# A change to a kernel

A Trainium2 kernel in Tile. Each change is traced through the code before it is run; then its result is given, and at the end why.

## The inputs

From the reference program:

~~~python
D_MODEL = 1024
BATCH = 1
SEQ = 512
DEPTH = 1
PLE_DIM = 256
D_FF = 2816
C_CONV = D_MODEL
CONV_WIDTH = 31
HEAD_DIM = 128
HEADS_PER_GROUP = 4
GROUPS = ((128, 1), (512, 4), (2048, 16))
N_GROUPS = len(GROUPS)
N_HEADS = HEADS_PER_GROUP * N_GROUPS
ATTN_W = N_HEADS * HEAD_DIM
ATTN_OUT_W = HEADS_PER_GROUP * HEAD_DIM
Q_BLOCK = 128
ROPE_THETA = 10000.0
EPS = 1e-6
NEG = -1e30
IN_SPLITS = (2 * C_CONV, ATTN_W, ATTN_W, ATTN_W, 2 * D_MODEL)
IN_W = sum(IN_SPLITS)
kernel_name = "hybrid_gated_conv_dilated_attn_block"
_drawn_inputs = setup_inputs
def setup_inputs(seed: int = 0) -> dict:
    key = jax.random.key(seed)
    ks = iter(jax.random.split(key, 32))
    f32 = jnp.float32
    def w(shape, fan_in, scale=1.0):
        return jax.random.normal(next(ks), shape, f32) * (scale * fan_in ** -0.5)
    def gain(shape):
        return 1.0 + 0.02 * jax.random.normal(next(ks), shape, f32)
    def bias(shape):
        return 0.02 * jax.random.normal(next(ks), shape, f32)
    x = jax.random.normal(next(ks), (BATCH, SEQ, D_MODEL), f32)
    p = jax.random.normal(next(ks), (DEPTH, BATCH, SEQ, PLE_DIM), f32)
    positions = jnp.broadcast_to(jnp.arange(SEQ, dtype=jnp.int32)[None], (BATCH, SEQ))
    L = DEPTH
    return {
        "x": x, "p": p, "positions": positions,
        "g_ffn1": gain((L, D_MODEL)),
        "w_ffn1_gate": w((L, D_MODEL, D_FF), D_MODEL),
        "w_ffn1_up": w((L, D_MODEL, D_FF), D_MODEL),
        "w_ffn1_down": w((L, D_FF, D_MODEL), D_FF),
        "g_mix": gain((L, D_MODEL)),
        "w_in": w((L, D_MODEL, IN_W), D_MODEL),
        "w_dw": w((L, CONV_WIDTH, C_CONV), CONV_WIDTH),
        "b_dw": bias((L, C_CONV)),
        "g_conv_ln": gain((L, C_CONV)),
        "b_conv_ln": bias((L, C_CONV)),
        "w_conv_out": w((L, C_CONV, D_MODEL), C_CONV),
        "w_attn_out": w((L, ATTN_OUT_W, D_MODEL), ATTN_OUT_W),
        "w_mix_out": w((L, D_MODEL, D_MODEL), D_MODEL),
        "g_ffn2": gain((L, D_MODEL)),
        "w_ffn2_gate": w((L, D_MODEL, D_FF), D_MODEL),
        "w_ffn2_up": w((L, D_MODEL, D_FF), D_MODEL),
        "w_ffn2_down": w((L, D_FF, D_MODEL), D_FF),
        "g_ple": gain((L, D_MODEL)),
        "w_ple_gate": w((L, D_MODEL, D_MODEL), D_MODEL),
        "w_ple_proj": w((L, PLE_DIM, D_MODEL), PLE_DIM),
        "g_final": gain((D_MODEL,)),
    }
def setup_inputs(seed=0):
    import zlib
    import numpy as np
    out = dict(_drawn_inputs(seed))
    spreads = {}
    factors = {'g_ffn1': 6.951,
     'g_mix': 7.745,
     'b_dw': 39.76,
     'g_conv_ln': 190.581,
     'b_conv_ln': 184.285,
     'g_ffn2': 29.745,
     'g_ple': 200.0,
     'g_final': 22.633,
     'w_ple_gate': 17.519,
     'p': 3.375,
     'w_ple_proj': 3.372}
    for name, (base, spread) in spreads.items():
        noise = np.random.default_rng([zlib.crc32(name.encode()), seed]).standard_normal(out[name].shape)
        drawn = base * np.exp(spread * noise) if base else spread * noise
        out[name] = __import__('jax').numpy.asarray(drawn.astype(out[name].dtype))
    for name, factor in factors.items():
        out[name] = (out[name] * factor).astype(out[name].dtype)
    return out
~~~

## The kernel

This version passes the check below. Parts that the changes do not touch are left out, as marked.

~~~python
import math
from contextlib import ExitStack
import numpy as np
import concourse.bass as bass
import concourse.tile as tile
from concourse import mybir
from concourse._compat import with_exitstack
F32 = mybir.dt.float32
F32R = mybir.dt.float32r
I32 = mybir.dt.int32
AF = mybir.ActivationFunctionType
OP = mybir.AluOpType
AX = mybir.AxisListType
PSUM = bass.MemoryType.PSUM
P = 128
S = 512
D = 1024
DF = 2816
KD = D // P
KF = DF // P
NB = S // P
# ... lines 22 to 33 left out
NT = 61
SLAB = 1024
NW = 16
RAW = 4
AHEAD = 2
N_NORM = {"1": ((0, 1, 2), (0, 1, 7)), "2": ((0, 0, 6), (0, 1, 3))}
# ... lines 40 to 57 stand in the diff
N_V0, N_V = 4, 1
N_TURN = 6
N_SOON = 2
N_GATE = 6
N_WARM = 10
def _pieces():
    rest, out = 2.0 * math.pi, []
    for _ in range(4):
        e = math.floor(math.log2(rest)) - 11
        p = math.floor(rest / 2.0 ** e) * 2.0 ** e
        out.append(p)
        rest -= p
# ... lines 70 to 82 stand in the diff
    out += ffn_order("1")
    for c in range(KD):
        out += [("win", 8 + c), ("win", c)]
    for s in range(NSLOT):
        out += [("v0", s)]
        for g in range(NG):
            out += [("win", 16 + 4 * g + s), ("win", 28 + 4 * g + s)]
        out += [("v", s, j) for j in range(2)]
    out += [("win", 48 + m) for m in range(KD)]
    out += [("win", 40 + m) for m in range(KD)]
    out += [("ao", j) for j in range(4)]
    out += [("co", m) for m in range(KD)]
    out += [("mx", m) for m in range(KD)]
    out += ffn_order("2")
    out += [("pT",), ("pp", 0), ("pp", 1)]
    out += [("pg", m) for m in range(KD)]
    return out
@with_exitstack
# ... lines 101 to 106 stand in the diff
    small = ctx.enter_context(tc.tile_pool(name="small", bufs=1))
    psum = ctx.enter_context(tc.tile_pool(name="psum", bufs=1, space=PSUM))
    dram = ctx.enter_context(tc.tile_pool(name="dram", bufs=1, space=bass.MemoryType.DRAM))
    ctx.enter_context(tc.manual_schedule())
    count = [0]
    def name(n):
        count[0] += 1
        return f"{n}_{count[0]}"
    def T(n, dt=F32, w=S):
        return act.tile([P, w], dt, name=name(n), tag="t", bufs=NT)
    def by_class(t):
        return t.rearrange("p (i c) -> p c i", c=NB)
    def classes(t):
        return t.rearrange("p (c i) -> p c i", c=NB)
    def by_block(t):
        return t.rearrange("p (c b i) -> p b c i", c=NB, b=NB)
    def blocks(t):
        return t.rearrange("p (b c i) -> p b c i", c=NB, b=NB)
    def bank(n="ps", tag="ps"):
        return psum.tile([P, S], F32, name=name(n), tag=tag, bufs=6 if tag == "ps" else 2)
    def tiny(n, w):
        return small.tile([P, w], F32, name=name(n), tag=f"tiny{w}", bufs=10)
# ... lines 129 to 143 stand in the diff
            return a["w_ple_gate"][:, :, key[1] * P:(key[1] + 1) * P].rearrange("m p i -> p m i")
        n = {"win": "w_in", "ao": "w_attn_out", "co": "w_conv_out", "mx": "w_mix_out", "pg": "w_ple_gate",
             "pp": "w_ple_proj"}[kind]
        return a[n][key[1]]
    def sources(key):
        if key[0] == "v0":
            return [(slice(2 * j, 2 * j + 2), slice(0, HD), blocks_of(a["w_v"][key[1], j], 2)[:, :, :HD])
                    for j in range(4)]
        if key[0] == "v":
# ... lines 153 to 159 stand in the diff
        return [(None, slice(0, src.shape[-1]), src)]
    def blocks_of(t, k):
        return t.rearrange("p (k c) -> p k c", k=k)
    def places(t, srcs):
        for ks, cs, src in srcs:
            yield t[:, cs] if ks is None else blocks_of(t, SLAB // cols(srcs))[:, ks, cs], src
    def cols(srcs):
        return max(c.stop for _, c, _ in srcs)
    def by_dma(key):
        return product(key) in BY_DMA or key[0] in POOLED + RAISED or key[0] == "gq" and key[2] > 0
    def product(key):
        return key[2] if key[0] in ("1", "2") else None
    def W(n, dt=F32):
        return wts.tile([P, SLAB], dt, name=name(n), tag="w", bufs=NW)
    def fetch(srcs, first_=False, hold=False):
        r = W("wh", F32R) if first_ else W("wr")
        if hold:
            V.memset(r[:, 0:1].bitcast(F32), 0.0)
        for to, src in places(r, srcs):
            (G if first_ else nc.sync).dma_start(to, src)
        return r if srcs[0][0] is not None else r[:, :cols(srcs)]
    def row_of(srcs):
        at, out = 0, []
        for src in srcs:
            out.append((None, slice(at, at + src.shape[-1]), src))
            at += src.shape[-1]
        return out
    quarters, mixed = {}, {}
    def load_one(hold=False):
        i = state["load"]
        key = order[i]
        q = product(key)
        if key[0] == "gq" or q is None:
# ... lines 193 to 201 stand in the diff
        state["sum"] = i + 1
        q = product(order[i])
        if q is None:
            return
        def z(k, pop=False):
            k = order[i][:2], k
# ... lines 208 to 238 stand in the diff
        spent[0] += a_
        spent[1] += v
    def remainder(l, h, srcs):
        spend(0.25 + l.shape[-1] * 0.00075)
        A.activation(l.bitcast(F32R), h, AF.Copy, scale=-1.0)
        for to, src in places(l, srcs):
            G.dma_start(to, src, accum_op=OP.add)
    def early_one():
        i = state["early"]
        state["early"] = i + 1
        if by_dma(order[i]):
            r = raws.pop(i)
            l = W("wl", F32R)[:, :r.shape[-1]]
            if product(order[i]) or order[i][0] in RAISED:
                h = W("wh", F32R)[:, :r.shape[-1]]
                remainder(l, r, row_of([r]))
                spend(0.25 + r.shape[-1] * 0.00075)
                A.activation(h, r, AF.Copy)
            else:
                h = r
                remainder(l, h.bitcast(F32), sources(order[i]))
            halves[i] = h, l
    def split_one():
# ... lines 262 to 265 left out
        r, q, kind = raws.pop(i), product(order[i]), order[i][0]
        if q is not None:
            w = r.shape[-1]
            h, l = W("wh", F32R)[:, :w], W("wl", F32R)[:, :w]
            spend(0.25 + w * 0.00075, 0.17 + w * 0.001)
            A.activation(h, r, AF.Copy)
            V.tensor_sub(l, r, h.bitcast(F32))
            halves[i] = h, l
        elif kind == "pg":
            hs, ls, low = [], [], W("wl", F32R)
            for c in range(2):
                z = r[:, c * S:(c + 1) * S]
                h, l = T("pgh", F32R), low[:, c * S:(c + 1) * S]
                A.activation(h, z, AF.Copy)
                V.tensor_sub(l, z, h.bitcast(F32))
                hs.append(h)
                ls.append(l)
            halves[i] = (hs, ls)
        else:
            w = r.shape[-1]
            h, l = W("wh", F32R)[:, :w], W("wl", F32R)[:, :w]
            halves[i] = (h, l)
            A.activation(h, r, AF.Copy)
            V.tensor_sub(l, r, h.bitcast(F32))
        state["split"] = i + 1
# ... lines 291 to 296 stand in the diff
        state["use"] = i + 1
        more, sums = (1, 1) if key[0] == "gq" else (MORE, SUMS)
# ... lines 299 to 306 stand in the diff
        return halves.pop(i)
    def mm3(ps, wh, wl, xh, xl, start, stop, part=False):
        PE.matmul(ps, wh, xh, start=start, stop=False, skip_group_check=part)
        PE.matmul(ps, wh, xl, start=False, stop=False, skip_group_check=part)
        PE.matmul(ps, wl, xh, start=False, stop=stop, skip_group_check=part)
    def unit(ps, key, xs, ks=range(KD), beside={}):
        h, l = slab(key)
        for k in ks:
            if k in beside:
                beside[k]()
            c = slice(k * P, (k + 1) * P)
            mm3(ps, h[:, c], l[:, c], xs[k][0], xs[k][1], k == ks[0], k == ks[-1])
    def split(src, n, scale=None, w=S):
        h, l = T(n + "h", F32R), T(n + "l", F32R)
        hh, ll = h[:, :w], l[:, :w]
        if scale is None:
            A.activation(hh, src, AF.Copy)
            V.tensor_sub(ll, src, hh.bitcast(F32))
        else:
            A.activation(hh, src, AF.Copy, scale=scale)
            V.scalar_tensor_tensor(ll, src, scale, hh.bitcast(F32), op0=OP.mult, op1=OP.subtract)
# ... lines 328 to 340 left out
    A.activation(warm, mean[:, 0:1], AF.Silu)
    p = bank("warm")
    for _ in range(N_WARM):
        PE.matmul(p[:, :P], one, one, start=True, stop=True)
# ... lines 345 to 347 left out
    def begin(norm):
        rs_ = [W("wr") for _ in range(2)]
        hl = [(W("wh", F32R), W("wl", F32R)) for _ in rs_]
        x = [res[:, c * S:(c + 1) * S] for c in range(KD)]
        xs = []
        cuts = [[(0, slice(0, 256)), (0, slice(512, 768))], [(0, slice(256, 512)), (0, slice(768, 1024))],
                [(1, slice(0, 512)), (1, slice(512, 1024))]]
# ... lines 355 to 361 stand in the diff
                A.activation(hl[i][0][:, c], rs_[i][:, c], AF.Copy)
                V.tensor_sub(hl[i][1][:, c], rs_[i][:, c], hl[i][0][:, c].bitcast(F32))
        nc.sync.dma_start(gx[:, :V_DW + S], a["gx"])
        piece(0, nc.scalar)
        for c in range(1, KD):
            nc.sync.dma_start(x[c], a["xT"][c - 1])
# ... lines 368 to 370 left out
        state["load"] = state["sum"] = state["early"] = state["split"] = 2
# ... lines 372 to 375 left out
        for c in range(KD):
            xs.append(split(x[c], "xs", gain(V_G1, c)))
# ... lines 378 to 381 left out
            if c == KD - 1:
# ... lines 383 to 390 left out
        V.tensor_scalar(t.bitcast(I32), m.bitcast(I32), 1, None, op0=OP.logical_shift_right)
        V.tensor_scalar(y.bitcast(I32), t.bitcast(I32), -1.0, MAGIC, op0=OP.mult, op1=OP.add)
        for _ in range(3):
# ... lines 394 to 396 left out
    class Norm:
        def __init__(self):
            self.acc = self.last = None
        def add(self, t):
            sq = T("sq")[:, :t.shape[-1]]
            A.activation(sq, t, AF.Square)
            self.flush()
            self.last = sq
        def flush(self):
            if self.acc is None:
                self.acc, self.last = self.last, None
            elif self.last is not None:
                V.tensor_add(self.acc, self.acc, self.last)
                self.last = None
        def by_token(self, diag=True):
# ... lines 412 to 416 left out
            for b in range(NB):
                for i, t in enumerate(every):
                    PE.matmul(p[:, b:b + 1], t[:, b * P:(b + 1) * P], mean[:, 0:1], start=i == 0,
                              stop=i == len(every) - 1)
            m, y, t = (small.tile([P, NB], F32, name=name(q), tag="nt" + q, bufs=2) for q in "myt")
            V.tensor_scalar(m, p[:, :NB], EPS, None, op0=OP.add)
            rsqrt(m, y, t)
            if diag:
# ... lines 425 to 427 left out
                self.diag = T("diag", F32R), T("diag", F32R)
                for d, z in zip(self.diag, (yh, yl)):
                    for b in range(NB):
                        V.tensor_scalar(d[:, b * P:(b + 1) * P], ident, z.bitcast(F32)[:, b:b + 1], None, op0=OP.mult)
            return y
        def spread(self):
            p = bank("R")
            PE.matmul(p, one_r, self.diag[0], start=True, stop=False)
            PE.matmul(p, one_r, self.diag[1], start=False, stop=True)
            self.diag = None
            return p
        def on_all(self):
# ... lines 440 to 451 stand in the diff
            next_job()
# ... lines 453 to 467 stand in the diff
                if k in beside:
                    beside[k]()
                h, l = us_[k // 4]
                for g, p in ((0, ps[0]), (4, ps[1])):
# ... lines 472 to 478 stand in the diff
                job(lambda t=t: A.activation(t, t, AF.Silu), 0.63)
            for t, p in zip(tu, pus):
# ... lines 481 to 487 stand in the diff
                w = 256 * len(names)
                if w == 256:
                    t = T("b", F32R)
                    h, l = t[:, :256], t[:, 256:]
                else:
                    h, l = T("bh", F32R), T("bl", F32R)
                job(lambda: A.activation(h, src, AF.Copy), 0.25 + w * 0.00075)
                def end():
                    V.tensor_sub(l, src, h.bitcast(F32))
                    for i, q in enumerate(names):
                        xn[c][q] = h[:, i * 256:(i + 1) * 256], l[:, i * 256:(i + 1) * 256]
                second.append(lambda: job(end, v=0.17 + w * 0.001))
            def flush(n):
                while len(second) > n:
                    second.pop(0)()
            def sub(o, p_, q_):
# ... lines 504 to 510 stand in the diff
                put(c, ("B11",), x[c][0][:, lo])
                put(c, ("B21", "B22"), x[c][1])
                flush(2)
            t12s = [T("t") for _ in x]
            for c, ((x1, x2), t12) in enumerate(zip(x, t12s)):
                sub(t12[:, lo], x1[:, hi], x1[:, lo])
                sub(t12[:, hi], x2[:, hi], t12[:, lo])
                put(c, ("T1", "T2"), t12)
                flush(2)
            for c, ((x1, x2), t12) in enumerate(zip(x, t12s)):
                t34 = T("t")
                sub(t34[:, lo], x2[:, hi], x1[:, hi])
                sub(t34[:, hi], x2[:, lo], t12[:, hi])
                put(c, ("T3", "T4"), t34)
                flush(2)
            flush(0)
        R = []
        spent[:] = 0.0, 0.0
        for j in range(EARLY):
            done = []
            for half in range(2):
                us_ = [slab(("gq", n, j, 2 * half + i)) for i in range(2)]
                fs = zip(N_NORM[n], (norm.by_token, lambda: R.append(norm.on_all())))
                done.append(plain(us_, {k: f for (*at, k), f in fs if at == [j, half]}))
                if j:
# ... lines 536 to 569 stand in the diff
                    A.activation(t[q], p, AF.Copy)
                    spend(0.63)
                elif q == "T4":
                    while "gate" not in t:
                        next_job()
# ... lines 575 to 581 stand in the diff
                    spend(0, 0.69)
                    if q == "B21":
                        job(lambda z=z: (A.activation(z, z, AF.Silu), t.update(gate=z)), 0.63)
                    elif q == "B22":
# ... lines 586 to 633 stand in the diff
        def first_(m):
            xs[m] = split(resid[m], "xs", gain(v, m))
        def second(m):
            norm.add(resid[m])
            seen.append(m)
            if len(seen) == KD:
                norm.flush()
        return first_, second
    bg = []
    def background(n):
        for _ in range(min(n, len(bg))):
            bg.pop(0)()
    tabs = {}
    def tables():
        ip = act.tile([P, S], I32, name="ipos", tag="t", bufs=NT)
        nc.sync.dma_start(ip, bass.AP(tensor=a["positions"].tensor, offset=a["positions"].offset, ap=[[0, P], [1, S]]))
        ang, n, nh, nl, e = T("ang"), T("n"), T("nh", F32R), T("nl"), T("e")
        sin, cos = e, nl
        tabs["sin"], tabs["cos"] = sin, cos
        c = TWO_PI
        def do(f, *p, **q):
            bg.append(lambda: f(*p, **q))
        def less(t, k, w):
            do(V.scalar_tensor_tensor, t, k, -w, t, op0=OP.mult, op1=OP.add)
        def reduce(t):
            do(V.tensor_scalar, n, t, 1.0 / (2.0 * math.pi), ROUND, op0=OP.mult, op1=OP.add)
            do(V.tensor_scalar, n, n, -ROUND, None, op0=OP.add)
            for w in c[:3]:
                less(t, n, w)
        do(V.tensor_copy, classes(ang), by_class(ip))
        do(V.tensor_scalar, ang, ang, freq, None, op0=OP.mult)
        do(V.tensor_scalar, ip, ang, 1.0 / (2.0 * math.pi), None, op0=OP.mult)
        do(V.tensor_copy, n, ip)
        do(V.tensor_copy, nh, n)
        do(V.tensor_sub, nl, n, nh.bitcast(F32))
        hi = nh.bitcast(F32)
        for k, w in ((hi, c[0]), (nl, c[0]), (hi, c[1])):
            less(ang, k, w)
        do(V.tensor_scalar, e, nl, -c[1], None, op0=OP.mult)
        less(e, hi, c[2])
        reduce(ang)
        reduce(e)
        do(V.tensor_add, ang, ang, e)
        for k, w in ((nl, c[2]), (hi, c[3]), (nl, c[3])):
            less(ang, k, w)
        reduce(ang)
        do(V.tensor_scalar, ang, ang, 3.1415925, -3.1415925, op0=OP.min, op1=OP.max)
        def end():
            A.activation(sin, ang, AF.Sin)
            V.scalar_tensor_tensor(n, ang, -1.0, ang, op0=OP.mult, op1=OP.max)
            V.tensor_scalar(n, n, -1.0, math.pi / 2, op0=OP.mult, op1=OP.add)
            A.activation(cos, n, AF.Sin)
            V.tensor_scalar(sin[0:64], sin[0:64], -1.0, None, op0=OP.mult)
        bg.append(end)
# ... lines 688 to 695 left out
    for at, w, c in ((2 * P, P, P), (3 * P, P, C_M[2] - P)):
# ... lines 697 to 705 left out
    def conv_start(cs, glus):
# ... lines 707 to 720 left out
        def end(c, acc):
            t = T("cv")
            A.activation(classes(t), by_class(acc), AF.Copy)
            conv[c] = t
# ... lines 725 to 735 left out
    R, glus, rcols = [], [], []
    late = None
    def glu(c, p1, p2, tg, g_, halves_=(0, 1)):
# ... lines 739 to 767 left out
    R, rcls = R[0], rcols[0]
    z = None
    def exchange(what, w, by_blk, by_cls):
        for i, (src, dst) in enumerate((by_blk, by_cls)):
# ... lines 772 to 789 left out
        for _ in range(min(n, len(soon))):
# ... lines 791 to 823 left out
    class Attention:
# ... lines 825 to 829 left out
        def place(self, x):
            lo = P if x == 0 else 0
            return self.sc[x // NB][:, x % NB * 2 * P + lo:(x % NB + 1) * 2 * P], lo
        def score(self, xs):
            bank_ = bank("sc")
            ps = [bank_[:, i * 2 * P:(i + 1) * 2 * P] for i in range(2)]
            for x, p in zip(xs, ps):
                b = x % NB
                c = slice(b * P, (b + 1) * P)
                if x < NB:
                    lo, q, k = self.place(x)[1], self.q[0], self.k[0]
# ... lines 841 to 845 left out
            for x, p in zip(xs, ps):
                t, lo = self.place(x)
# ... lines 848 to 852 left out
        def last(self):
            return self.scores(range(NB, 2 * NB))
        def soft(self, xs):
# ... lines 856 to 858 left out
            def exp(x):
                t, _ = self.place(x)
# ... lines 861 to 885 left out
        def scale(self, xs):
            for x in xs:
                t, _ = self.place(x)
                A.activation(t, t, AF.Copy, scale=self.f[0][:, x:x + 1])
        def turn(self, i):
            p, n = bank("pt"), 0
            for j in range(2):
                for z in range(2):
                    if i < 2:
# ... lines 895 to 897 left out
                        src = self.sc[0][:, b * 2 * P + (P if z == 0 else 0):][:, :P]
                    else:
                        src = self.sc[1][:, (2 * (i - 2) + j) * 2 * P + z * P:][:, :P]
# ... lines 901 to 908 left out
        def values(self, i):
# ... lines 910 to 912 left out
            for j in range(2):
# ... lines 914 to 919 left out
                else:
                    for g in range(2):
                        z = slice((2 * j + g) * P, (2 * j + g + 1) * P)
                        vh, vl = (t[:, g * HD:(g + 1) * HD] for t in self.v[2 * (i - 2) + j])
                        PE.matmul(self.po[:, j * P:(j + 1) * P], vl, ph[:, z], start=j == g == 0, stop=False,
                                  skip_group_check=True)
                        PE.matmul(sums(self.po, j), vh, parts(pt, z), start=False, stop=j == g == 1,
                                  skip_group_check=True)
# ... lines 928 to 938 left out
        def step(self, n, lag=0):
# ... lines 940 to 953 left out
    before = None
    for s in range(NSLOT):
# ... lines 956 to 959 left out
        v0 = T("v0")
# ... lines 961 to 984 left out
        v0 = None
        q = k = None
        pv = [bank("pv") for _ in range(2)]
        for j in range(2):
            wh, wl = (blocks_of(z, 4) for z in slab(("v", s, j)))
            for kk in range(4):
                for c in range(NB):
                    xh, xl = (classes(z)[:, c] for z in us[4 * j + kk])
                    po, at = pv[c // 2][:, c % 2 * 2 * P:(c % 2 + 1) * 2 * P], 4 * j + kk
# ... lines 994 to 1011 left out
        before, now = now, None
    sg, cv = {}, []
    ln = Norm()
    lead = {}
# ... lines 1016 to 1021 left out
            V.tensor_mul(conv[c], conv[c], lead["R"])
# ... lines 1023 to 1028 left out
        PE.matmul(p, mean, summed[0], start=True, stop=True)
# ... lines 1030 to 1034 left out
    def both(f, p, g, q):
# ... lines 1036 to 1042 left out
    def half():
# ... lines 1044 to 1069 left out
    before = None
# ... lines 1071 to 1086 left out
    for m in range(KD):
# ... lines 1088 to 1092 left out
        mg.append(split(t, "mg"))
    cv.clear()
    xs, norm = [None] * KD, Norm()
    nxt2 = into(V_G2, xs, norm, h)
    for m in range(KD):
        p = bank("px")
# ... lines 1099 to 1102 left out
    mg.clear()
    gs, gnorm = [None] * KD, Norm()
    ffn("2", xs, norm, h, into(V_GP, gs, gnorm, h))
    row, gf = dram.tile([1, D], F32, name="row"), [T("gf") for _ in range(2)]
    nc.sync.dma_start(row.rearrange("o (c p e) -> o c p e", c=KD, e=1), bass.AP(
        tensor=a["gx"].tensor, offset=a["gx"].offset + V_GF, ap=[[0, 1], [1, KD], [V_DW + S, P], [1, 1]]))
    for c in range(2):
        nc.sync.dma_start(gf[c], row[0:1, c * S:(c + 1) * S].partition_broadcast(P))
    row = None
    pTh, pTl = slab(("pT",))
    pp = {}
# ... lines 1114 to 1120 stand in the diff
                xh, xl = (by_class(z[:, kk * S:(kk + 1) * S])[:, b] for z in (pTh, pTl))
                PE.matmul(p, xh, wh[:, kk], start=kk == 0, stop=False)
                PE.matmul(p, xl, wh[:, kk], start=False, stop=False)
# ... lines 1124 to 1129 stand in the diff
        for k in ks:
            for b, j, z, p in units:
                xh, xl = (t[:, b * P:(b + 1) * P] for t in gs[k])
                wh, wl = (t[j][:, z] for t in kept[k])
                p = p[:, :z.stop - z.start]
                PE.matmul(p, xh, wh, start=k == 0, stop=False)
                PE.matmul(p, xl, wh, start=False, stop=False)
                PE.matmul(p, xh, wl, start=False, stop=k == KD - 1)
    def turned(b, j, z):
        p = bank("hT", "cv")
        for i in range(z.start // P, z.stop // P):
            PE.transpose(p[:, i * P - z.start:(i + 1) * P - z.start], h[4 * j + i][:, b * P:(b + 1) * P], ident)
        return p
    def close(b, j, z, p, hT):
        w = z.stop - z.start
        t, u = T("gt")[:, :w], T("hg")[:, :w]
        A.activation(t, p[:, :w], AF.Sigmoid, scale=r[:, b:b + 1])
# ... lines 1147 to 1149 left out
        A.activation(u, t, AF.Square, scale=D ** -0.5, accum_out=part)
# ... lines 1151 to 1245 left out
~~~

## The check

Each version is built for the chip and then run in the instruction-level simulator with its race detector on. The run must end, and the outputs must be finite and agree with the reference within bounds. A version can fail by a data race, a semaphore race, a deadlock, NaN or inf, wrong values, a read of memory that it has not written, or a refusal by the build. The simulator fills memory that was never written with NaN and refuses most reads of bytes that still belong to an earlier tile. Tile gives a tile its slot at its first write; tiles of one tag take their slots in the order in which the code first writes them, while other ready work may be reordered; a deadlock over slots is found when the kernel is built. The race detector takes semaphore waits and drains, with what follows from them, as order. Queue order serves between TensorE's matmuls and transposes, except in the row-tile case below; on another engine it does not order a compute instruction's write after an earlier compute instruction's read, whatever the distance. It also counts as data races, when nothing orders them, two engines on one PSUM bank and 32-partition quadrant, reads included; two matmuls from different row tiles of one tiling mode into one bank and quadrant; and two Pool instructions in which different Q7 cores both read or both write the same 16 partitions, the cores being counted from each operand's start partition. A wait on an engine's compute instruction covers its earlier compute instructions. Most reads of SBUF or PSUM bytes last written under another tensor's name are refused, padding included.

## Change 1, to the kernel above

~~~diff
--- before.py
+++ after.py
@@ -40,18 +40,27 @@
 BEHIND = 1.0
 LATE = 2
 HOLD = 4
-N_TAB = {3: 1, 4: 1, 5: 1, 6: 1}
+LEAD = {"T4": 5, "B11": 3, "B21": 3}
+NEXT = 3
 EARLIER = 4
+FORMS_ = True
+FIRST = False
 MORE = 1
 SUMS = 2
 A11, A12, A21, A22 = range(4)
 PRODUCTS = ("B11", "B21", "T2", "T1", "T3", "B22", "T4")
 EARLY = 2
-ROUNDS = (range(8), range(8, 16), range(16, 22))
-PLAN = (("gu", 2), ("gu", 3), ("gu", 4), ("dn", 0, 0, 8), ("gu", 5), ("gu", 6), ("gu", 7), ("gu", 8),
-        ("dn", 1, 0, 4), ("gu", 9), ("gu", 10), ("dn", 1, 4, 8), ("dn", 2, 0, 8))
+ROUNDS = ((0, 2), (2, 3), (5, 3), (8, 3))
+PLAN = (("gu", 2), ("gu", 3), ("gu", 4), ("gu", 5), ("dn", 1, 0), ("dn", 1, 1), ("gu", 6), ("gu", 7), ("gu", 8),
+        ("dn", 2, 0), ("dn", 2, 1), ("gu", 9), ("gu", 10), ("dp", 0), ("dn", 3, 0), ("dn", 3, 1))
+AFTER = {"B11": 1, "B21": 1, "T2": 1, "T1": 1, "T3": 2, "B22": 2}
+TABLES = {"B21": 1, "T3": 1, "B22": 1, "T1": 1}
+TABLES_P = 1
+TABLES_D = {"B21": 1, "T3": 1, "B22": 1, "T4": 1}
+QUOTA = {"T4": 2, "B11": 3, "B21": 2, "T2": 1, "T1": 3, "T3": 3, "B22": 3}
+POOL_SUMS = False
 POOLED = ("win", "v", "ao")
-RAISED = ("d1", "d2", "v0")
+RAISED = ("dp", "v0")
 BY_DMA = ("B11", "B21", "T4")
 N_GLU = (0, 0) + (6,) * 14
 N_QK = ((2, 0, 1),) * 6
@@ -70,13 +79,17 @@
     return out
 TWO_PI = _pieces()
 ROUND = 12582912.0
+def chunks(j):
+    for at, k in ROUNDS:
+        if at <= j < at + k:
+            return at + j, at + j + k
 def ffn_order(n):
     out = [("gq", n, j, q) for j in range(EARLY) for q in range(4)]
     for step in PLAN:
-        if step[0] == "gu":
+        if step[0] == "dp":
+            out += [("dp", n, step[1], m) for m in range(0, KD, 2)]
+        else:
             out += [(n, step, q) for q in PRODUCTS]
-        else:
-            out += [("d" + n, m, step[1]) for m in range(*step[2:])]
     return out
 def slab_order():
     out = []
@@ -101,6 +114,7 @@
 def block_kernel(ctx: ExitStack, tc: tile.TileContext, a, out):
     nc = tc.nc
     V, A, PE, G = nc.vector, nc.scalar, nc.tensor, nc.gpsimd
+    FORMS = G if FORMS_ else V
     const = ctx.enter_context(tc.tile_pool(name="const", bufs=1))
     act = ctx.enter_context(tc.tile_pool(name="act", bufs=1))
     wts = ctx.enter_context(tc.tile_pool(name="wts", bufs=1))
@@ -129,15 +143,16 @@
     order = slab_order()
     state = {"load": 0, "sum": 0, "early": 0, "split": 0, "use": 0}
     raws, halves = {}, {}
-    def quarter(n, j, q):
+    def quarter(n, step, q):
         x_, y = divmod(q, 2)
-        w = a["w_ffn%s_%s" % (n, ("gate", "up")[x_])]
-        return [w[2 * j + i][:, y * S:(y + 1) * S] for i in range(2)]
+        if step[0] == "gu":
+            w = a["w_ffn%s_%s" % (n, ("gate", "up")[x_])]
+            return [w[c][:, y * S:(y + 1) * S] for c in chunks(step[1])]
+        at, k = ROUNDS[step[1]]
+        at = (2 * at + y * k) * P
+        return [a["w_ffn%s_down" % n][4 * x_ + 2 * step[2] + i][:, at:at + k * P] for i in range(2)]
     def source(key):
         kind = key[0]
-        if kind in ("d1", "d2"):
-            ks = ROUNDS[key[2]]
-            return a["w_ffn%s_down" % kind[1]][key[1]][:, ks[0] * P:(ks[-1] + 1) * P]
         if kind == "pT":
             return a["pT"]
         if kind == "pg":
@@ -153,7 +168,10 @@
             return [(slice(2 * i, 2 * i + 2), slice(0, 2 * HD), blocks_of(a["w_v"][key[1], 2 * key[2] + i], 2)[:, :, HD:])
                     for i in range(2)]
         if key[0] == "gq":
-            return row_of(quarter(*key[1:]))
+            return row_of(quarter(key[1], ("gu", key[2]), key[3]))
+        if key[0] == "dp":
+            at, k = (2 * P * z for z in ROUNDS[key[2]])
+            return row_of([a["w_ffn%s_down" % key[1]][key[3] + i][:, at:at + k] for i in range(2)])
         src = source(key)
         if len(src.shape) == 3:
             return [(slice(0, KD), slice(0, P), src)]
@@ -193,9 +211,9 @@
             raws[i] = fetch(sources(key), first_=key[0] in POOLED or key[0] == "gq" and by_dma(key), hold=hold)
         elif q == "B11":
             for z in (A21, A22, A11):
-                quarters[key[:2], z] = fetch(row_of(quarter(key[0], key[1][1], z)))
+                quarters[key[:2], z] = fetch(row_of(quarter(key[0], key[1], z)))
         elif q == "B21":
-            quarters[key[:2], A12] = fetch(row_of(quarter(key[0], key[1][1], A12)))
+            quarters[key[:2], A12] = fetch(row_of(quarter(key[0], key[1], A12)))
         state["load"] = i + 1
     def sum_one():
         i = state["sum"]
@@ -208,31 +226,34 @@
             return quarters.pop(k) if pop else quarters[k]
         k = order[i][:2]
         w = z(A22).shape[-1]
-        if q in PRODUCTS[:4]:
+        E = G if POOL_SUMS and k[1][0] == "dn" else V
+        if q in PRODUCTS[:4] and E is V:
             spend(0, 0.17 + w * 0.001)
         if q == "B11":
             r = z(A11)
+            raws[i + 6] = z(A22)
             mixed[k, 1] = W("s1")[:, :w]
-            V.tensor_add(mixed[k, 1], z(A21), z(A22))
+            E.tensor_add(mixed[k, 1], z(A21), z(A22))
         elif q == "B21":
             r = z(A12)
             mixed[k, 2] = W("s2")[:, :w]
-            V.tensor_sub(mixed[k, 2], mixed[k, 1], z(A11))
+            E.tensor_sub(mixed[k, 2], mixed[k, 1], z(A11))
         elif q == "T2":
             r = mixed[k, 2]
             s3 = z(A21, True)
-            V.tensor_sub(s3, z(A11, True), s3)
+            E.tensor_sub(s3, z(A11, True), s3)
             mixed[k, 3] = s3
         elif q == "T1":
             r = mixed.pop((k, 1))
             mixed[k, 4] = W("s4")[:, :w]
-            V.tensor_sub(mixed[k, 4], z(A12, True), mixed.pop((k, 2)))
+            E.tensor_sub(mixed[k, 4], z(A12, True), mixed.pop((k, 2)))
         elif q == "T3":
             r = mixed.pop((k, 3))
         elif q == "B22":
             r = mixed.pop((k, 4))
         else:
-            r = z(A22, True)
+            quarters.pop((k, A22))
+            return
         raws[i] = r
     spent = [0.0, 0.0]
     def spend(a_=0.0, v=0.0):
@@ -291,6 +312,13 @@
     def ahead(what, one, to):
         while state[what] < min(to, len(order)):
             one()
+    def soon_(i, to):
+        while state["early"] < min(to + 1, len(order)):
+            j = state["early"]
+            lead = EARLIER if order[i][0] not in ("1", "2") else NEXT
+            if j - i > (LEAD.get(product(order[j]), 9) if product(order[j]) else lead):
+                break
+            early_one()
     def slab(key):
         i = state["use"]
         assert order[i] == key, (order[i], key)
@@ -299,8 +327,10 @@
         for j in range(i + 1, i + AHEAD + sums + 1):
             ahead("load", load_one, j + 1)
             ahead("sum", sum_one, j + 1)
-            ahead("early", early_one, min(j, i + EARLIER) + 1)
+            soon_(i, j)
             ahead("split", split_one, min(j, i + AHEAD) + 1)
+        if state["early"] < len(order) and product(order[state["early"]]) == "T4":
+            soon_(i, i + LEAD["T4"])
         ahead("load", load_one, i + AHEAD + RAW + 1)
         if product(order[min(i + AHEAD + RAW, len(order) - 1)]):
             ahead("load", load_one, i + AHEAD + RAW + more + 1)
@@ -355,7 +385,7 @@
         def piece(j, queue):
             for i, c in cuts[j]:
                 g, at = divmod(c.start, S)
-                src = quarter("1", 0, (A11, A12)[i])[g]
+                src = quarter("1", ("gu", 0), (A11, A12)[i])[g]
                 queue.dma_start(rs_[i][:, c], src[:, at:at + c.stop - c.start])
         def part(j):
             for i, c in cuts[j]:
@@ -440,12 +470,13 @@
             p, R = self.spread(), T("R")
             A.activation(R, p, AF.Copy)
             return R
-    jobs = []
-    def job(f, a_=0.0, v=0.0):
-        jobs.append((f, a_, v))
-    def next_job():
-        f, a_, v = jobs.pop(0)
-        spend(a_, v)
+    jobs, later = [], []
+    def job(f, a_=0.0, v=0.0, queue=jobs):
+        queue.append((f, a_, v))
+    def next_job(queue=None):
+        f, a_, v = (queue or jobs or later).pop(0)
+        if queue is not later:
+            spend(a_, v)
         f()
     def work(t):
         while jobs and all(x_ + y <= t or not y for x_, y in zip(spent, jobs[0][1:])):
@@ -453,15 +484,61 @@
         spent[:] = [max(x_ - t, 0.0) for x_ in spent]
     def ffn(n, xs, norm, resid, after):
         lo, hi = slice(0, 256), slice(256, 512)
-        hid = []
-        spare = []
-        xn = [None] * 4
-        def keep(ts):
+        hid = {}
+        pairs = {}
+        xn = [{} for _ in range(4)]
+        def keep(j, ts, tile_=None):
+            if j >= EARLY:
+                waiting.append((j, ts, tile_))
+                return
             hl = [(T("hidh", F32R), T("hidl", F32R)) for _ in ts]
             for t, (h, l) in zip(ts, hl):
-                job(lambda t=t, h=h: A.activation(h, t, AF.Copy), 0.63)
-            for t, (h, l) in zip(ts, hl):
-                job(lambda t=t, h=h, l=l: (V.tensor_sub(l, t, h.bitcast(F32)), hid.append((h, l))), v=0.69)
+                job(lambda t=t, h=h: A.activation(h, t, AF.Copy), queue=later)
+            for c, t, (h, l) in zip(chunks(j), ts, hl):
+                job(lambda c=c, t=t, h=h, l=l: (V.tensor_sub(l, t, h.bitcast(F32)), hid.update({c: (h, l)})), queue=later)
+        early = []
+        waiting = []
+        def form():
+            j, (x1, x2), tile_ = waiting.pop(0)
+            second, t = [], {"tile": tile_}
+            pairs[j] = {}
+            def sub(o, half, p_, q_):
+                def f():
+                    if o not in t:
+                        t[o] = T("t")
+                    FORMS.tensor_sub(t[o][:, half], p_(), q_())
+                job(f, v=0.43 if FORMS is V else 0, queue=later)
+            def put(names, src):
+                w, at = 256 * len(names), []
+                def first_():
+                    if w == 256:
+                        z = T("b", F32R)
+                        at.extend((z[:, :256], z[:, 256:]))
+                    else:
+                        at.extend((T("bh", F32R), T("bl", F32R)))
+                    A.activation(at[0], src(), AF.Copy)
+                def end():
+                    V.tensor_sub(at[1], src(), at[0].bitcast(F32))
+                    for i, q in enumerate(names):
+                        pairs[j][q] = tuple(z[:, i * 256:(i + 1) * 256] for z in at)
+                job(first_, 0.25 + w * 0.00075, queue=later)
+                second.append(lambda: job(end, v=0.17 + w * 0.001, queue=later))
+            put(("B11",), lambda: x1[:, lo])
+            put(("B21", "B22"), lambda: x2)
+            sub(0, lo, lambda: x1[:, hi], lambda: x1[:, lo])
+            sub(0, hi, lambda: x2[:, hi], lambda: t[0][:, lo])
+            second.pop(0)()
+            put(("T1", "T2"), lambda: t[0])
+            second.pop(0)()
+            sub(1, lo, lambda: x2[:, hi], lambda: x1[:, hi])
+            sub(1, hi, lambda: x2[:, lo], lambda: t[0][:, hi])
+            second.pop(0)()
+            put(("T3", "T4"), lambda: t[1])
+            second.pop(0)()
+            job(t.clear, queue=later)
+        def form_up_to(j):
+            while waiting and waiting[0][0] <= j:
+                form()
         def plain(us_, beside):
             ps = bank("pg"), bank("pu")
             for k in range(KD):
@@ -472,7 +549,7 @@
                     c = slice((g + k % 4) * P, (g + k % 4 + 1) * P)
                     mm3(p, h[:, c], l[:, c], xs[k][0], xs[k][1], k == 0, k == KD - 1)
             return ps
-        def gated(pgs, pus, R):
+        def gated(j, pgs, pus, R):
             tg, tu = [T("tg") for _ in pgs], [T("tu") for _ in pus]
             for t, p in zip(tg, pgs):
                 job(lambda t=t, p=p: V.tensor_mul(t, p, R), v=0.69)
@@ -481,7 +558,7 @@
                 job(lambda t=t, p=p: V.tensor_mul(t, p, R), v=0.69)
             for t, g in zip(tu, tg):
                 job(lambda t=t, g=g: V.tensor_mul(t, t, g), v=0.69)
-            keep(tu)
+            early.append(tu)
         def normed(R):
             second = []
             def put(c, names, src):
@@ -504,7 +581,6 @@
                 job(lambda: V.tensor_sub(o, p_, q_), v=0.43)
             x = [[T("xn"), T("xn")] for _ in xn]
             for c in range(4):
-                xn[c] = {}
                 for x_, k in zip(x[c], (c, c + 4)):
                     job(lambda x_=x_, k=k: V.scalar_tensor_tensor(
                         x_, resid[k], gain(V_G1 if n == "1" else V_G2, k), R, op0=OP.mult, op1=OP.mult), v=0.75)
@@ -536,34 +612,37 @@
                     work(10.9)
             if j == 0:
                 R = R[0]
-            gated(*done, R)
+            gated(j, *done, R)
             if j == 0:
                 normed(R)
                 spend(0, BEHIND)
                 work(10.9)
         xs.clear()
         done = R = None
+        def quarters_of(p, q, h, l, xs_):
+            w = len(xs_)
+            at = [(p[:, g * 256:(g + 1) * 256], slice((g * w + k) * P, (g * w + k + 1) * P), *x_)
+                  for k, x_ in enumerate(xs_) for g in range(2)]
+            for i, (o, c, th, tl) in enumerate(at):
+                PE.matmul(o, h[:, c], th, start=q in ("B11", "B21", "T1") and i == 0, stop=False, skip_group_check=True)
+                PE.matmul(o, h[:, c], tl, start=False, stop=False, skip_group_check=True)
+            for i, (o, c, th, tl) in enumerate(at):
+                PE.matmul(o, l[:, c], th, start=False, stop=i >= len(at) - 2, skip_group_check=True)
         def gate_up(j):
             ps = {q: bank(q) for q in ("pa", "pe", "pd")}
             into_ = {"B11": "pa", "B21": "pe", "T2": "pa", "T1": "pd", "T3": "pa", "B22": "pd", "T4": "pa"}
             t = {}
             us_ = W("u")
+            if waiting:
+                form()
             both = us_.rearrange("p (c s) -> p c s", s=S)
             for q in PRODUCTS:
                 h, l = slab((n, ("gu", j), q))
                 p = ps[into_[q]]
                 while any(q not in z for z in xn):
                     next_job()
-                for k in range(4):
-                    th, tl = xn[k][q]
-                    for g in range(2):
-                        c = slice((g * 4 + k) * P, (g * 4 + k + 1) * P)
-                        mm3(p[:, g * 256:(g + 1) * 256], h[:, c], l[:, c], th, tl,
-                            q in ("B11", "B21", "T1") and k == g == 0, k == 3, True)
-                m = N_TAB.get(j, 0) if n == "1" else 0
-                background(m)
-                spend(0, 0.7 * m)
-                if j > EARLY:
+                quarters_of(p, q, h, l, [z[q] for z in xn])
+                if j > EARLY and not FIRST:
                     work(2.88)
                 if q in ("B11", "T2", "T1"):
                     t[q] = T("p")
@@ -575,7 +654,9 @@
                     V.tensor_mul(both[:, :, lo], p.rearrange("p (c s) -> p c s", s=256),
                                  t["gate"].rearrange("p (c s) -> p c s", s=256))
                     spend(0, 0.69)
-                    keep([both[:, i] for i in range(2)])
+                    keep(j, [both[:, i] for i in range(2)], us_)
+                    if j not in (ROUNDS[1][0] + ROUNDS[1][1], ROUNDS[2][0] + ROUNDS[2][1]):
+                        form()
                 else:
                     z = t[{"B21": "B11", "T3": "T1", "B22": "T2"}[q]]
                     V.tensor_add(z, z, p)
@@ -586,48 +667,111 @@
                         job(lambda z=z: A.activation(z, z, AF.Silu), 0.63)
                         job(lambda: V.tensor_mul(both[:, :, hi], t["T1"].rearrange("p (c s) -> p c s", s=256),
                                                  t["T2"].rearrange("p (c s) -> p c s", s=256)), 0, 0.69)
-                if j == EARLY:
+                if j == EARLY or FIRST:
                     work(2.88)
-        def down(r, first_, end):
-            ks = ROUNDS[r]
-            if n == "1" and r == len(ROUNDS) - 1:
-                spare.append(T("h"))
-            for m in range(first_, end):
-                while len(hid) <= ks[-1] and m > first_:
-                    next_job()
+                for _ in range(min(QUOTA.get(q, 0), len(later))):
+                    next_job(later)
+                background(TABLES.get(q, 0))
+        spare = []
+        def add(m, half, p, into_=None):
+            p = p.rearrange("p (c s) -> p c s", s=256)
+            a_, b_ = resid[m], resid[m + 1]
+            if into_:
+                for i, t in enumerate((a_, b_)):
+                    V.scalar_tensor_tensor(classes(into_[i])[:, :, half.start // NB:half.stop // NB], by_class(p[:, i]), 0.5,
+                                           by_class(t[:, half]), op0=OP.mult, op1=OP.add)
+            elif b_.tensor is a_.tensor and b_.offset == a_.offset + S:
+                t = bass.AP(tensor=a_.tensor, offset=a_.offset, ap=[a_.ap[0], [S, 2], [1, S]])[:, :, half]
+                V.scalar_tensor_tensor(t, p, 0.5, t, op0=OP.mult, op1=OP.add)
+            else:
+                for i, t in enumerate((a_, b_)):
+                    V.scalar_tensor_tensor(t[:, half], p[:, i], 0.5, t[:, half], op0=OP.mult, op1=OP.add)
+            spend(0, 0.75)
+        squares = []
+        def flush(queue, to=None):
+            while queue:
+                if to is None:
+                    next_job(queue)
+                else:
+                    to.append(queue.pop(0))
+        def down(r, g_):
+            at, k_ = ROUNDS[r]
+            ps = {q: bank(q) for q in ("pa", "pe", "pd")}
+            into_ = {"B11": "pa", "B21": "pe", "T2": "pa", "T1": "pd", "T3": "pa", "B22": "pd", "T4": "pa"}
+            goes = {"B11": (0, lo), "B21": (0, lo), "T2": (0, hi), "T1": (4, hi), "T3": (4, hi), "B22": (0, hi), "T4": (4, lo)}
+            last = r == len(ROUNDS) - 1
+            for q in PRODUCTS:
+                h, l = slab((n, ("dn", r, g_), q))
+                p = ps[into_[q]]
+                for k in range(k_):
+                    while q not in pairs.get(at + k, ()):
+                        next_job(later)
+                quarters_of(p, q, h, l, [pairs[at + k].pop(q) if g_ else pairs[at + k][q] for k in range(k_)])
+                m = goes[q][0] + 2 * g_
+                if last and n == "1" and q in ("B21", "T3", "B22", "T4"):
+                    if not spare:
+                        spare.extend(T("h") for _ in range(4))
+                    new = spare[:2] if q in ("B21", "B22") else spare[2:4]
+                    add(m, goes[q][1], p, new)
+                    if q in ("B22", "T4"):
+                        spare.extend(resid[m:m + 2])
+                        resid[m:m + 2] = new
+                    if q == "T4":
+                        del spare[:4]
+                else:
+                    add(m, goes[q][1], p)
+                if last and q in ("B22", "T4"):
+                    for i in range(2):
+                        job(lambda m=m + i: after[0](m), queue=later)
+                        squares.append((lambda m=m + i: after[1](m), 0, 0))
+                    if g_ and n == "1":
+                        flush(later)
+                if last and g_ == 0 and q == "T4":
+                    flush(squares, later)
+                if last and g_ and q == "T4":
+                    flush(squares, later)
+                    if n == "1":
+                        flush(later)
+                elif last and g_:
+                    for _ in range(min(AFTER.get(q, 0), len(later))):
+                        next_job(later)
+                background(TABLES_D.get(q, 0))
+                work(k_ * 0.72)
+        def down_plain(r):
+            at, k_ = (2 * z for z in ROUNDS[r])
+            for m in range(KD):
                 p = bank("pd")
-                key = "d" + n, m, r
-                h, l = slab(key)
-                for i, k in enumerate(ks):
-                    while len(hid) <= k:
-                        next_job()
-                    c = slice(i * P, (i + 1) * P)
-                    mm3(p, h[:, c], l[:, c], hid[k][0], hid[k][1], i == 0, k == ks[-1])
-                background(2)
-                spend(0, 1.4 if bg else 0)
-                work(len(ks) * 0.68)
-                spend(0, 0.69)
-                if n == "1" and r == len(ROUNDS) - 1:
-                    old, resid[m] = resid[m], spare[0]
-                    V.scalar_tensor_tensor(classes(resid[m]), by_class(p), 0.5, by_class(old), op0=OP.mult, op1=OP.add)
-                    spare[0] = old
-                else:
-                    V.scalar_tensor_tensor(resid[m], p, 0.5, resid[m], op0=OP.mult, op1=OP.add)
-                if r == len(ROUNDS) - 1:
-                    for f in after:
-                        f(m)
+                if m % 2 == 0:
+                    h, l = slab(("dp", n, r, m))
+                for i in range(k_):
+                    while at + i not in hid:
+                        next_job(later)
+                    c = slice((m % 2 * k_ + i) * P, (m % 2 * k_ + i + 1) * P)
+                    mm3(p, h[:, c], l[:, c], hid[at + i][0], hid[at + i][1], i == 0, i == k_ - 1)
+                V.scalar_tensor_tensor(resid[m], p, 0.5, resid[m], op0=OP.mult, op1=OP.add)
+                spend(0, 0.75)
+                for _ in range(min(3, len(later))):
+                    next_job(later)
+                background(TABLES_P)
+                work(k_ * 0.68)
+            hid.clear()
         for key in PLAN:
-            if key == ("gu", 3) and n == "1":
-                tables()
             if key[0] == "gu":
+                if key[1] >= KF // 2 - EARLY:
+                    j = key[1] - KF // 2 + EARLY
+                    keep(j, early[j])
+                    early[j] = None
                 gate_up(key[1])
                 if key[1] == KF // 2 - 1:
                     xn.clear()
+            elif key[0] == "dp":
+                while waiting:
+                    form()
+                down_plain(key[1])
             else:
+                if n == "1" and key[1:] == (2, 0):
+                    tables()
                 down(*key[1:])
-                if key[1:] == (key[1], key[2], KD) and key[3] == KD:
-                    for k in ROUNDS[key[1]]:
-                        hid[k] = None
         work(999)
     def into(v, xs, norm, resid):
         seen = []
@@ -1114,7 +1258,7 @@
     for j in range(2):
         wh, wl = (z.rearrange("p (i k m) -> p k i m", i=4, k=2) for z in slab(("pp", j)))
         for b in range(NB):
-            if j and b == 1:
+            if j and b == 3:
                 r = gnorm.by_token(diag=False)
             p = bank("pp")
             for kk in range(2):
@@ -1124,6 +1268,8 @@
                 PE.matmul(p, xh, wl[:, kk], start=False, stop=kk == 1)
             pp[b, j] = T("pp")
             A.activation(pp[b, j], p, AF.Copy)
+            for _ in range(min(len(later), 3)):
+                next_job(later)
     pTh = pTl = wh = wl = None
     sums, done = {}, {}
     def products(units, ks=range(KD)):
~~~

### Trace

1. Hunks in order.
- Constants: ROUNDS becomes (start, count) pairs, PLAN gains seven-product "dn" steps and "dp"; LEAD, NEXT, QUOTA, AFTER and TABLES set the pacing.
- `chunks`, `ffn_order`: indices of hidden chunks and slab order.
- `FORMS = G`: subtractions on Pool.
- `quarter`, `source`, `sources`, `load_one`: shapes of down slabs (tag "w").
- `sum_one`: T4's raw is set at B11. `soon_`/`slab`: time of `early_one`.
- `begin`: call signature.
- `jobs, later`: a second queue.
- `ffn`: `keep`, `form`, `quarters_of`, `gate_up`, `add`, `down`, `down_plain`; tags "t" (61), "w" (16), "ps" (6).
- Tail: `by_token` at b == 3, and `later` is drained in the pp loop.

2. Indices. `return at + j, at + j + k` gives j=0: (0,2); j=1: (1,3); j=2: (4,7); j=4: (6,9); j=10: (18,21). All 22 chunks occur once. The down quarter takes columns `(2 * at + y * k) * P`; for round (2,3) the halves are chunks 4..6 and 7..9, which are the first and second members of the pairs for j=2,3,4. Row pair `4 * x_ + 2 * step[2] + i` meets `m = goes[q][0] + 2 * g_`. Width is 2*3*128 = 768, and `(g * w + k) * P` with w=3 reads exactly that layout. For gate_up w=4 and width is 1024. These match.

3. Are the seven products recombined correctly? Sums: S1=A21+A22, S2=S1-A11, S3=A11-A21, S4=A12-S2. Forms: T1=B12-B11, T2=B22-T1, T3=B22-B12, T4=B21-T2, as `sub(1, hi, x2[:, lo], t[0][:, hi])` writes. pa holds P(B11), then +T2, +T3, +T4; pd holds T1, then +B22; pe holds B21. `goes` gives C11 = B11+B21, C12 = (B11+T2)+(T1+B22), C22 = (B11+T2+T3)+T1, C21 = pa after T4. All four are the Winograd results.

4. PSUM bits. `start=q in ("B11", "B21", "T1") and i == 0` clears the bank once. The third matmul is the first to write columns 256..511, with start False; the Trainium skill's PSUM page says bits left clear by the first flag cause an overwrite, so the second half starts fresh. T2, T3, T4 and B22 add on set bits. VectorE reads between products go through tiles that Tile tracks. Banks: three of six per step, so two steps overlap at most. Closed.

5. Could a form read u before its high half exists? The high half is written by a `jobs` entry, `V.tensor_mul(both[:, :, hi], ...)`, queued at B22; `form` puts its reads into `later`, which does not follow `jobs`. The second `later` job reads all of x2, and `QUOTA["T4"]` is 2. So the multiply must be popped before T4's quota.
For j>2: at B22 slab spends V 1.19 (T2 sum) plus 0.69 carried from T3, and A 2.04 (early B21); work(2.88) clears both. Then the add spends V 0.69. At T4 the slab spends V 1.19 (T1 sum, w=1024); the next split is B21, done by DMA. Work(2.88): Silu needs A 0.63, the multiply needs 1.88+0.69 = 2.57, under 2.88. Both are popped before keep.
Where a dp follows (j=10), A is 2.04+0.63 = 2.67 and V is smaller; popped.
For j=2, work stands at the end of B22 and again in T4 after form and before the quota. The gated(1) backlog precedes the gate job, which `while "gate" not in t` empties. With no carry, V is 1.19+0.69+0.69 = 2.57. The margin is 0.31, so this is narrow, but it closes on the printed costs; the earlier carry depends partly on left-out lines.

6. Is every pair formed before use? form runs at T4 for j=2,3,4,6,7,9,10; for 5 and 8 at the start of gate_up(6) and gate_up(9). dn 1 needs 2,3,4; dn 2 needs 5,6,7; dn 3 needs 8,9,10. Unrun jobs are pulled by `while q not in pairs.get(at + k, ())`. hid 0..3 come from keep(0), keep(1) at gu 9 and 10, before "dp".

7. Slots of "t" in FFN 2, the tightest. In FFN 1's last round four T("h") tiles enter and four old `res` slices are reused (`spare.extend(resid[m:m+2])`, `del spare[:4]`), so if h keeps those tiles, it holds four "t" slots. xn holds 4*7 = 28, early 4: 36 in all. In gate_up(8): pairs 5 and 6 hold 14, making 50, and p tiles reach 3 at T1, making 53. form(7) has used 2 jobs at the previous T4, then 3, 2, 1, 3: the ninth to eleventh are sub1 hi, the T1/T2 end and the T3/T4 first. t[0]'s last access is the T1/T2 end, just before bh/bl of T3/T4. So pairs 7 hold 7 and t[1] one: 53+8 = 61, exactly NT.
Does the transient before it exceed this? Before T3/T4: 5 pair tiles plus two temporaries, 53+7 = 60. It fits.
FFN 1 in dn 2: 28+4+21 and 6 table tiles is 59. In gu 10, after two hidh tiles at B22: 28+4+2+2+14+3+6 = 59 at most.

8. Slots of "w", 16. At use of B21: halves of three products 6, T4's h,l 2, raws T3 and B22 2, next quarters 4, previous u 1: 15. At T3 with u5 held across dn 1: halves 6, B11's pair 2, quarters 4, s1, s2, u: 15. During dp, second slab: halves 8, quarters and sums 6, u10: 15. u gets its slot only at its first write, at T4. No total exceeds 16.

9. T4's raw. `raws[i + 6] = z(A22)` is set in B11's sum, which runs by use index T4-9; early T4 runs at T4-5. A22 is only read afterwards (S1), and `quarters.pop` drops the name later. S3 overwrites A21 only. Early B11 runs at lead 3 with its sum done by then. Closed.

10. Legality. Pool subtractions read and write SBUF float32 at partition 0 on every operand, so each Q7 core keeps its own 16 partitions. `add` has one PSUM input, as the PSUM page allows. The hand-built AP steps `[S, 2]` inside the row of `res`, partition in dim 0, guarded by tensor and offset equality. In the permuted write, `half.start // NB` gives 0:64 and 64:128, shape [128,4,64] on both sides.

11. Residual reuse. `new` for g_=0 is written lo by B21 and hi by B22 (rows 0,1), hi by T3 and lo by T4 (rows 4,5), each after the old tile's other addend. g_=1 reuses slices whose last read precedes in code. after[0] is queued only after B22 or T4, when both halves exist. For FFN 2 at most 16 jobs stay in `later`; seven pp units drain 21 before `by_token` at j=1, b=3, so gnorm is complete.

12. Weighing. No printed line gives a certain fault. The riskiest new access is form's read of x2, closed by T4's work popping the high multiply at 2.57 of 2.88; second is the "t" count, which meets 61 exactly. A slot deadlock would be the likeliest failure if a left-out tile stays alive there. The forecast is a pass.

Verdict before the run: it passes the check (chance of passing: 73 in 100).

### Result

The version read memory that it had not written, or went out of bounds.

~~~text
RuntimeError: Attempt to read data for sbuf tensor u_129_615 (id: 128) accessed memory that's potentially conflicting with
  - wl_143_696 (line 191, id: 142)
~~~

## Trying a fix

The message says that a read through `u_129_615` met bytes still held under `wl_143_696`. By the printed name order this is likely gate_up(2) of FFN 1: `wl` is named during its products, and `u` takes a slot only at its first write, in T4. The high half `both[:, :, hi]` comes from a `jobs` entry queued at B22, while the new `form` reads all of `x2` from `later`, whose second job falls within T4's quota. Step 5 relied on `work(2.88)` with no carry, but every `next_job()` forced by a missing xn product or by `"gate"` adds its cost to `spent`, so `work` can stop before the multiply. The repair must order the multiply before any job that reads it. Waiting in T4 ahead of `keep` serves every reader, later forms included.

~~~diff
--- before.py
+++ after.py
@@ -655,4 +655,6 @@
                                  t["gate"].rearrange("p (c s) -> p c s", s=256))
                     spend(0, 0.69)
+                    while "whole" not in t:
+                        next_job()
                     keep(j, [both[:, i] for i in range(2)], us_)
                     if j not in (ROUNDS[1][0] + ROUNDS[1][1], ROUNDS[2][0] + ROUNDS[2][1]):
@@ -666,6 +668,7 @@
                     elif q == "B22":
                         job(lambda z=z: A.activation(z, z, AF.Silu), 0.63)
-                        job(lambda: V.tensor_mul(both[:, :, hi], t["T1"].rearrange("p (c s) -> p c s", s=256),
-                                                 t["T2"].rearrange("p (c s) -> p c s", s=256)), 0, 0.69)
+                        job(lambda: (V.tensor_mul(both[:, :, hi], t["T1"].rearrange("p (c s) -> p c s", s=256),
+                                                  t["T2"].rearrange("p (c s) -> p c s", s=256)), t.update(whole=True)),
+                            0, 0.69)
                 if j == EARLY or FIRST:
                     work(2.88)
~~~

Both halves of `u` are now emitted before `keep` hands the tile on, whatever `spent` holds. Once `gate` is set, at most the second Silu and the multiply remain ahead, and neither makes a new tile, so the counts for tags "t" and "w" should not grow. The pacing moves only slightly. The main risk is a second fault behind the first, above all the tag "t" total, which step 7 puts at exactly 61. A pass is more likely than not. Chance of passing: 72 in 100.

The patched version passed the check.

The pass confirms that the multiply was ordered too late and that forcing it cures the fault; the patched version was not run on a chip. It does not prove every count in step 7, nor that `gate_up(2)` was the failing call, which the try inferred from name order that rests partly on left-out lines. The patch gives up only the freedom to queue the high multiply past `keep`. The printed lines show no other place to mend.

## Why change 1 failed

The deciding rule is the check's: most reads of SBUF or PSUM bytes last written under another tensor's name are refused. `form` puts its reads into `later`, and at T4 `while "gate" not in t` drains `jobs` only up to the gate's Silu.

In `gate_up(2)`, `gated(1)`'s six multiplies stand ahead. The printed costs leave its last two for T4, where they are popped by force: V 1.19 + 1.38 + 0.69 = 3.26. The high multiply would make 3.95, above 2.88, so `work` leaves it queued, and `QUOTA["T4"]` then pops two `later` jobs, the second a copy of all of `x2`.

Before the change one FIFO protected these lines: `keep`'s jobs followed the multiply in `jobs`.

A chip (not run) would be harmed: by the emitted order the copy takes stale weight bytes as its high part. The low part, subtracted after the multiply, then carries nearly the whole value, so the low-by-low term that the products leave out is no longer small.

The trace in hindsight. Step 5 raised the exact suspicion and closed it wrongly: "With no carry, V is 1.19+0.69+0.69 = 2.57." It noted that `while "gate" not in t` empties the `gated(1)` backlog, but assumed that the forced pops cost nothing.

Walking the six multiplies through `work(2.88)` shows it, with no older job or cost carried in; a carry could only leave more of them. B11's `slab` spends V 2.38, a T1 sum and a T2 split, so none fits. B21 pops one. T2 pops one more, then stops at the second Silu, which A has no room for. T1 pops none, T3 and B22 one each. Two remain for T4, and 2.57 becomes 3.95. The remark that the carry rests on left-out lines gave no reason to close.

Step 12 then rested its pass on that figure. Step 8's remark that u takes its slot at T4 was right, and explains how a tile named later could hold the bytes first. Step 7's count of exactly 61, the other worry, did not stop the patched version.

To carry over. When a change moves readers to a second job queue, check that the writer in the first queue is always popped before any reader can be, for example by a forced pop. If only a time budget orders them, charge every forced pop to it, on the first trip with its inherited backlog.
